# A change to a kernel

A Trainium2 kernel in raw Bass. Each change is traced through the code before it is run; then its result is given, and at the end why.

## The inputs

From the reference program:

~~~python
D_MODEL = 1024
BATCH = 1
SEQ = 256
DEPTH = 2
HEAD_DIM = 64
HEADS_A = 8
HEADS_B = 8
HEADS_C = 8
WIDTH = HEADS_A * HEAD_DIM
N_BRANCH = 3
ROPE_DIM = HEAD_DIM // 4
ROPE_THETA = 500000.0
MOBA_BLOCK = 256
MOBA_TOPK = 3
MOBA_Q_CHUNK = 32
IDX_HEADS = 8
IDX_DIM = 64
DSA_TOPK_MAX = 256
Q_BLOCK = 128
RMS_EPS = 1e-6
SECTION_SIZES = (
    WIDTH, WIDTH, WIDTH, WIDTH,
    WIDTH, WIDTH, WIDTH, WIDTH,
    WIDTH, WIDTH, WIDTH, WIDTH,
    IDX_HEADS * IDX_DIM, IDX_DIM, IDX_HEADS,
    HEADS_C,
    N_BRANCH * D_MODEL,
)
D_IN = sum(SECTION_SIZES)
SPLIT_POINTS = tuple(int(v) for v in np.cumsum(SECTION_SIZES)[:-1])
GRID_W = 64
CTX_LEN = 256
N_FOURIER_GROUPS = 4
FOURIER_GROUP_DIM = D_MODEL // 8
FOURIER_WIDTH = N_FOURIER_GROUPS * FOURIER_GROUP_DIM
N_SGU_HEADS = 4
SGU_HEAD_DIM = D_MODEL // 8
SGU_WIDTH = N_SGU_HEADS * SGU_HEAD_DIM
CHUNK = 128
EVEN_IN_WIDTH = FOURIER_WIDTH + 2 * SGU_WIDTH
EVEN_OUT_WIDTH = FOURIER_WIDTH + SGU_WIDTH
NA_HEADS = 16
def setup_inputs(seed=0):
    out = dict(first_inputs(seed))
    for name, value in second_inputs(seed + 1).items():
        if name != "x":
            out[name + "_2"] = value
    return out
def setup_inputs(seed=0):
    import zlib
    import numpy as np
    out = dict(_drawn_inputs(seed))
    spreads = {}
    factors = {'norm_gain': 3.842,
     'even_b_s_2': 3.418,
     'odd_q_g_2': 8.0,
     'odd_k_g_2': 8.0,
     'odd_rpb_2': 38.052,
     'ffn_conv_b_2': 8.0}
    for name, (base, spread) in spreads.items():
        noise = np.random.default_rng([zlib.crc32(name.encode()), seed]).standard_normal(out[name].shape)
        drawn = base * np.exp(spread * noise) if base else spread * noise
        out[name] = __import__('jax').numpy.asarray(drawn.astype(out[name].dtype))
    for name, factor in factors.items():
        out[name] = (out[name] * factor).astype(out[name].dtype)
    return out
~~~

## The kernel

This version passes the check below. Parts that the changes do not touch are left out, as marked.

~~~python
from contextlib import ExitStack
import numpy as np
import concourse.bass as bass
from concourse import mybir
F32 = mybir.dt.float32
F32R = mybir.dt.float32r
ALU = mybir.AluOpType
ACT = mybir.ActivationFunctionType
AX = mybir.AxisListType
P = 128
D = 1024
KC = D // P
# ... lines 13 to 25 left out
NEG = -1.0e30
FILL = -3.0e38
TAKEN = -3.4e38
# ... lines 29 to 39 stand in the diff
for _name, _count in (("norm_gain", 16), ("final_gain", 8), ("norm1", 16), ("norm2", 16), ("conv_w", 132),
                      ("conv_b", 44), ("c", 8), ("c_ctx", 8), ("q_g", 1), ("k_g", 1), ("pad", 6), ("ada_b", 96)):
    ROWS[_name] = _n
    _n += _count
VROWS = 384
assert _n <= VROWS
def constants():
# ... lines 47 to 56 left out
    t["rope"] = np.stack([rc, rs], 1)
    tri = (np.arange(2)[None, :, None] * P + i[:, None, None]) >= np.arange(SEQ)[None, None, :]
    t["causal"] = np.where(tri, 0.0, NEG).astype(np.float32)
    upto = (np.arange(2)[None, :, None] * P + i[:, None, None]) <= np.arange(SEQ)[None, None, :]
    t["upto"] = upto.astype(np.float32)
    pick = np.zeros((P, 8), np.float32)
# ... lines 63 to 69 stand in the diff
    s = 1.0 / np.sqrt(SEQ * P)
    ts = np.stack([np.cos(a) * s, -np.sin(a) * s], 1).astype(np.float32)
    t["dft_t"] = np.ascontiguousarray(ts.reshape(2, P, 2, SEQ).transpose(1, 0, 2, 3))
    heads = (np.arange(16)[None, None, :] == 2 * np.arange(KC)[None, :, None] + (i // 64)[:, None, None])
    t["head_sum"] = heads.astype(np.float32)
    t["head_spread"] = np.ascontiguousarray(heads.transpose(2, 1, 0)).astype(np.float32)
    col = np.arange(64)
# ... lines 77 to 86 left out
        self.part = "start"
        self.layer = 0
    def step(self, *names):
        self.count[self.part] += 1
        for name in names:
            self.names[(self.part, name)] = self.count[self.part]
        return 1
# ... lines 94 to 109 left out
    def at(self, name, before=False):
        if before and self.part == "layer":
            return self.layer * self.total("layer") + (self.total("start") + self.known.get(("layer", name), 0))
        for part in (self.part, "layer", "start"):
            if (part, name) in self.known and not (before and part == "end"):
                return self.value(part, self.known[(part, name)])
        assert not self.known, name
        return 1
# ... lines 118 to 122 left out
def layer_units():
# ... lines 124 to 126 left out
    for n in range(3):
        for half in range(2):
            units += [("gate", n * 4 + half * 2), ("gate", n * 4 + half * 2 + 1), ("branch", n * 2 + half)]
    units += [("out", i) for i in range(4)]
    return units
BATCHES = [(x, qt, hg) for x in "iabc" for qt in range(2) for hg in range(2)]
def layer_order():
# ... lines 134 to 148 stand in the diff
                order.append(("turn", k - 1, 1))
            if k < len(BATCHES):
# ... lines 151 to 166 left out
        if n == 43:
            order.append(("merged",))
# ... lines 169 to 177 stand in the diff
assert len(UNITS) % SLOTS == 0
JOBS = {}
for _kind, _i in UNITS:
    for _j in range(2 if _kind == "branch" else 1):
        JOBS[(_kind, _i, _j)] = len(JOBS)
assert len(JOBS) % BANKS == 0
JOB_AT = {n: job for job, n in JOBS.items()}
def end_order():
    order = [("final norm",), ("ctx",)]
    def all_squares(tag):
        order.extend(("squares", tag, c) for c in range(KC))
        order.extend(("sums", tag, c) for c in range(KC))
    def units(kind, n):
        for i in range(n):
            order.append(("unit", kind, i))
# ... lines 193 to 198 left out
        for grp in range(2):
# ... lines 200 to 232 left out
    for kind in ("nk", "nv"):
# ... lines 234 to 252 left out
    return 1 if kind in ("nq", "wo", "up1", "down0", "down1") else 2
END_JOBS = {}
for _kind, _i in END_UNITS:
    for _j in range(end_jobs(_kind)):
# ... lines 257 to 259 left out
    if kind in ("f", "u", "vs", "nq", "nk", "nv"):
        return "act"
    return "dve"
def evacuator(kind):
    return "dve" if kind in ("branch", "out", "ga", "gb", "gc") else "act"
def mod_col(part):
    return part * KC
def program(nc, ins, out, known):
    with ExitStack() as ctx:
        at = [DMA_SCRATCH]
        def sb(name, shape, dt=F32, offset=None):
            size = 4 * int(np.prod(shape[1:]))
            if offset is None:
                offset = at[0]
                at[0] += (size + 31) // 32 * 32
            return nc.alloc_sbuf_tensor_at(name, shape, dt, offset=offset)
        def bank(name, shape):
            return ctx.enter_context(nc.psum_tensor(name, shape, F32))
        def sem(name):
# ... lines 279 to 290 stand in the diff
        h_hi = sb("h_hi", [P, KC, SEQ], F32R)
        h_lo = sb("h_lo", [P, KC, SEQ], F32R)
# ... lines 293 to 316 left out
        branch_y = turned[:, 0:2, :]
        pick = sb("pick", [P, 8])
# ... lines 319 to 326 stand in the diff
        w_f = sb("w_f", [P, 2, 16])
        f_abs = sb("f_abs", [P, 2, 8])
# ... lines 329 to 335 left out
        s_f = sb("s_f", [P, 2, KC])
        used1 = at[0]
        at[0] = base
# ... lines 339 to 393 left out
        assert used1 <= SBUF_BYTES, used1
        banks_g = bank("banks_g", [P, BANKS, 512])
        bank_g = [banks_g[:, i, :] for i in range(BANKS)]
        bank_s = bank("bank_s", [P, 4, SEQ])
        bank_t = bank("bank_t", [P, 4, P])
        bank_o = bank("bank_o", [P, 512])
# ... lines 400 to 405 stand in the diff
        stored = sem("stored")
        ctx_loaded = sem("ctx_loaded")
        end_loaded = sem("end_loaded")
        odd_loaded = sem("odd_loaded")
        bias_loaded = [sem(f"bias_loaded{n}") for n in range(3)]
        sp_passed, dve_passed, pe_passed = sem("sp_passed"), sem("dve_passed"), sem("pe_passed")
        pe_, act_, dve_, pool_ = (Steps(known.get(n)) for n in ("pe", "act", "dve", "pool"))
        every = (pe_, act_, dve_, pool_)
        def enter(part, layer=0):
# ... lines 415 to 421 left out
        for u, (kind, i) in enumerate(END_UNITS):
# ... lines 423 to 442 left out
        def _(sp):
            enter("start")
            sp.dma_start(ident[:, :], ins["ident"]).then_inc(x_loaded, 16)
            sp.dma_start(vec_in, ins["vectors"].rearrange("(a p) f -> p a f", p=P)).then_inc(x_loaded, 16)
            sp.dma_start(x_in, ins["x"][0].rearrange("(t p) f -> p t f", p=P)).then_inc(x_loaded, 16)
            with sp.Fori(0, DEPTH) as layer:
                enter("layer", layer)
                w_in_l = ins["w_in"][bass.ds(layer, 1)].rearrange("l (c p) n -> (l p) c n", p=P)
                def columns(c0, n):
                    return w_in_l[:, :, c0:c0 + n]
                sp.wait_ge(pe_steps, pe_.at("small", before=True))
                for d0, c0, n in ((0, K_IDX0, 64), (64, K_IDX0, 80)):
# ... lines 455 to 464 stand in the diff
                        n, half = divmod(i, 2)
                        src = ins["w_branch"][bass.ds(layer, 1), n].rearrange("l (c p) n -> (l p) c n", p=P)[
                            :, :, half * 512:half * 512 + 512]
# ... lines 468 to 477 stand in the diff
                            src = columns(MERGE0 + i * 256, 256)
                        elif kind == "qi":
                            src = columns(Q_IDX0 + i * 256, 256)
                        else:
# ... lines 482 to 497 stand in the diff
                    src = ins["w_up"][int(kind[2])].rearrange("(c p) (g n) -> p c g n", p=P, g=2)
                    for gv in range(2):
                        sp.dma_start(slot.rearrange("p (c g n) -> p c g n", c=KC, g=2)[:, :, gv, :],
                                     src[:, :, gv, i * P:i * P + P]).then_inc(raw_loaded[u % SLOTS], 16)
                    continue
                if kind in ("down0", "down1"):
                    grp, m = divmod(i, KC)
                    rows = slice(grp * (D_FF // 2), (grp + 1) * (D_FF // 2))
                    src = ins["w_down"][int(kind[4]), rows, m * P:m * P + P].rearrange("(c p) n -> p c n", p=P)
                    dst = slot[:, 0:FC // 2 * P].rearrange("p (c n) -> p c n", c=FC // 2)
                else:
# ... lines 509 to 512 left out
                    src = ins[name].rearrange("(c p) n -> p c n", p=P)[:, :, c0 + i * 256:c0 + i * 256 + 256]
                sp.dma_start(dst, src).then_inc(raw_loaded[u % SLOTS], 16)
            sp.wait_ge(act_steps, act_.at("out1"))
            sp.dma_start(out.rearrange("o (t p) f -> p (o t) f", p=P), out_sb[:, :, :]).then_inc(stored, 16)
            sp.wait_ge(stored, 16)
        @block.tensor
        def _(pe):
            enter("start")
            pe.sem_inc(pe_steps, pe_.total("layer") or 1)
            pe.wait_ge(x_loaded, 16 * 3)
            for b in range(4):
                for j in range(2):
                    for t in range(2):
                        dst = [bank_s[:, 0:2, :], bank_s[:, 2:4, :], bank_o[:, :].rearrange("p (j t) -> p j t", j=2),
                               bank_m[:, :].rearrange("p (j t) -> p j t", j=2)][b][:, j, t * P:t * P + P]
                        last = nc.tensor.transpose(dst, x_in[:, t, (2 * b + j) * P:(2 * b + j + 1) * P], ident[:, :])
                last.then_inc(pe_steps, pe_.step(f"x turned{b}"))
            for a in range(3):
                last = nc.tensor.transpose(bank_t[:, a, :], vec_in[:, a, :], ident[:, :])
            last.then_inc(pe_steps, pe_.step("vec turned"))
            def sum_squares():
                pe.wait_ge(dve_steps, dve_.at("mod now", before=True) if pe_.part == "layer" else dve_.at("mod now"))
                for t in range(2):
                    for j in range(2):
                        last = nc.tensor.matmul(bank_m[:, SUM_COL + t:SUM_COL + t + 1],
                                                qk[1][:, j, t * P:t * P + P], ones[:, 0:1],
                                                start=j == 0, stop=j == 1)
# ... lines 540 to 545 stand in the diff
                u = 0
                bank_m_read = []
                for what, *arg in ORDER:
# ... lines 549 to 559 stand in the diff
                        if kind in ("qi", "qa") and i == 0:
                            need.append("h lo1")
                        if kind == "branch" and i % 2 == 0:
                            need.append(f"o lo{7 + 4 * (i // 2)}")
                        if kind == "out" and i == 0:
                            need.append("merged lo1")
                        for j in range(2 if kind == "branch" else 1):
                            k = JOBS[(kind, i, j)]
                            gb = bank_g[k % BANKS]
                            b3 = (k - BANKS) % len(JOBS)
                            who = evacuator(JOB_AT[b3][0])
                            if who == "dve":
                                need.append(("<" if k < BANKS else "") + f"empty{b3}")
                            else:
                                pe.wait_ge(act_steps, act_.at(f"empty{b3}", before=k < BANKS))
# ... lines 575 to 587 stand in the diff
                                        for n, (a, w) in enumerate(((h_lo, wh), (h_hi, wl), (h_hi, wh))):
                                            last = nc.tensor.matmul(ov[:, t, :], a[:, c, t * P:t * P + P], w[:, c, :],
                                                                    start=c == 0 and n == 0,
                                                                    stop=c == KC - 1 and n == 2)
                            else:
                                ov = gb[:, :].rearrange("p (m t) -> p m t", m=2)
                                ah, al, a0 = (o_hi, o_lo, 4 * (i // 2)) if kind == "branch" else (h_hi, h_lo, 0)
                                for m in range(2):
                                    m0 = j * 256 + m * P
                                    for c in range(kcs):
                                        for n, (w, a) in enumerate(((wl, ah), (wh, al), (wh, ah))):
                                            last = nc.tensor.matmul(ov[:, m, :], w[:, c, m0:m0 + P], a[:, a0 + c, :],
                                                                    start=c == 0 and n == 0,
# ... lines 601 to 606 stand in the diff
                        if i == 0:
# ... lines 608 to 615 stand in the diff
                        pe.wait_ge(dve_steps, dve_.at("token rstd"))
                        for t in range(2):
                            last = nc.tensor.matmul(bank_o[:, t * P:t * P + P],
# ... lines 619 to 622 left out
                    elif what == "small":
                        pe.wait_ge(small_loaded, layer * 32 + 32)
                        pe.wait_ge(act_steps, act_.at("root"))
                        for c in range(KC):
                            pe.wait_ge(dve_steps, dve_.at(f"h{c}"))
                            pe.sem_inc(pe_passed, 1)
# ... lines 629 to 648 left out
                    elif what == "scores":
# ... lines 650 to 652 left out
                        need = ["<masked15"] if k == 0 else [f"masked{k - 1}"] if k > 4 else []
# ... lines 654 to 658 left out
                        else:
                            qs = ks = qk[SETS[x]]
                            kc = 4
                            if x == "c":
                                pe.wait_ge(act_steps, act_.latest(f"empty{JOBS[('kc', 1, 0)]}", "csum"))
# ... lines 664 to 709 left out
            for what, *arg in END:
                if what == "unit":
# ... lines 712 to 718 left out
                    wh = w_hi[:, st, 0:kcs * wide].rearrange("p (c n) -> p c n", c=kcs)
                    wl = w_lo[:, st, 0:kcs * wide].rearrange("p (c n) -> p c n", c=kcs)
# ... lines 721 to 746 left out
                    if (kind, i) in (("vs", 0), ("up0", 0), ("up1", 0)):
# ... lines 748 to 753 left out
                        for c in range(KC):
                            pe.wait_ge(dve_steps, dve_.at(a_ready[c]))
                            for j, m in pieces:
                                gb = bank_g[END_JOBS[(kind, i, j)] % BANKS]
# ... lines 758 to 773 left out
                    for j in range(end_jobs(kind)):
                        k = END_JOBS[(kind, i, j)]
                        bank_empty(k)
                        gb = bank_g[k % BANKS]
# ... lines 778 to 866 left out
                elif what == "qk sum":
                    x, half = arg
                    src = qk_sq[:, :, :].rearrange("p a (b t) -> p (a b) t", b=2) if x == "q" else qk_sq
# ... lines 870 to 886 left out
                elif what == "near scores":
# ... lines 888 to 891 left out
                    if b == 0:
                        pe.wait_ge(act_steps, act_.at(f"empty{END_JOBS[('nv', 3, 1)]}"))
# ... lines 894 to 900 left out
                elif what == "near turn":
                    b, = arg
                    pe.wait_ge(dve_steps, dve_.at(f"near probs{b}"))
                    for hf in range(2):
# ... lines 905 to 911 left out
                        last.then_inc(pe_steps, pe_.step(f"near turn{b} {hf}"))
                elif what == "near values":
# ... lines 914 to 916 left out
                    if b >= 2:
                        pe.wait_ge(dve_steps, dve_.at(f"near lo{b - 2}"))
# ... lines 919 to 925 left out
                elif what == "finish":
                    pe.wait_ge(dve_steps, dve_.at(f"empty{len(END_JOBS) - 1}"))
# ... lines 928 to 936 left out
        def _(act):
            enter("start")
            act.sem_inc(act_steps, act_.total("layer") or 1)
            act.dma_start(rope[:, :, :], ins["rope"]).then_inc(consts_loaded, 16)
# ... lines 941 to 947 stand in the diff
            for b in range(4):
                act.wait_ge(pe_steps, pe_.at(f"x turned{b}"))
                src = [bank_s[:, 0:2, :], bank_s[:, 2:4, :], bank_o[:, :].rearrange("p (j t) -> p j t", j=2),
                       bank_m[:, :].rearrange("p (j t) -> p j t", j=2)][b]
                nc.scalar.activation(x_t[:, 2 * b:2 * b + 2, :], src, ACT.Copy).then_inc(act_steps, act_.step("x"))
# ... lines 953 to 959 left out
            nc.scalar.activation(vec[:, :].rearrange("p (a b) -> p a b", a=3), bank_t[:, 0:3, :], ACT.Copy
                                 ).then_inc(act_steps, act_.step("vec"))
# ... lines 962 to 971 stand in the diff
                    act.wait_ge(raw_loaded[u % SLOTS], loaded(u, layer))
                    act.wait_ge(pe_steps, pe_.at(f"unit{(u - SLOTS) % len(UNITS)}", before=u < SLOTS))
                    nc.scalar.activation(w_hi[:, u % SLOTS, :], raw[:, u % SLOTS, :], ACT.Copy
                                         ).then_inc(act_steps, act_.step(f"hi{u}"))
                u = 0
                for what, *arg in ORDER:
                    if what == "unit":
# ... lines 979 to 981 left out
                        for j in range(2 if kind == "branch" else 1):
                            k = JOBS[(kind, i, j)]
                            gb = bank_g[k % BANKS][:, :].rearrange("p (m t) -> p m t", m=2)
# ... lines 985 to 991 left out
                            elif kind == "gate":
                                if i == 0:
                                    act.wait_ge(dve_steps, dve_.at("rope kb"))
                                if i >= 2:
                                    act.wait_ge(dve_steps, dve_.at(f"empty{JOBS[('branch', (i - 2) // 2, i % 2)]}"))
                                dst = gates[:, i % 2, :, :]
                            elif kind[0] == "g":
# ... lines 999 to 1011 stand in the diff
                            if kind[0] == "g":
                                nc.scalar.activation(dst, gb, ACT.Tanh, scale=0.5).then_inc(
                                    act_steps, act_.step(f"tanh{k}", f"empty{k}"))
# ... lines 1015 to 1020 stand in the diff
                        squares(i)
                    elif what == "norm":
                        act.wait_ge(pe_steps, pe_.at("sumsq"))
                        nc.scalar.activation(token_root1[:, :], bank_m[:, SUM_COL:SUM_COL + 2], ACT.Sqrt,
                                             scale=1.0 / D, bias=eps[:, 0:1]).then_inc(act_steps, act_.step("root"))
                        for half in range(2):
                            c = slice(4 * half, 4 * half + 4)
                            act.wait_ge(dve_steps, dve_.at(f"h{4 * half + 3}"))
                            nc.scalar.activation(h_hi[:, c, :], h[:, c, :], ACT.Copy
                                                 ).then_inc(act_steps, act_.step(f"h hi{half}"))
# ... lines 1031 to 1042 left out
                    elif what == "csum":
# ... lines 1044 to 1046 left out
                        nc.scalar.activation(csum_q[:, :, :], bank_o[:, 32:48].rearrange("p (a b) -> p a b", a=2),
                                             ACT.Copy).then_inc(act_steps, act_.step("csum"))
# ... lines 1049 to 1087 left out
            def high(u):
                n = size(END_UNITS[u][0])
                act.wait_ge(raw_loaded[u % SLOTS], end_value[u])
                act.wait_ge(pe_steps, pe_.at(f"unit{len(UNITS) - SLOTS + u if u < SLOTS else u - SLOTS}",
                                             before=u < SLOTS))
# ... lines 1093 to 1099 left out
            def load_bias(n):
                qt, h4 = divmod(n, 4)
                for r in range(2):
                    src = bass.AP(ins["rpb"].tensor, ((2 * qt + r) * 16 + 4 * h4) * 4 * 31, [[1, 64], [31, 16], [1, 64]])
# ... lines 1104 to 1118 left out
            for what, *arg in END:
                if what == "unit":
# ... lines 1121 to 1141 left out
                    for j in range(end_jobs(kind)):
# ... lines 1143 to 1146 left out
                        gb = bank_g[k % BANKS]
                        fn = ACT.Copy
                        src = gb[:, :]
# ... lines 1150 to 1155 left out
                        elif kind == "vs":
                            fn = ACT.Gelu_apprx_tanh
                            src = gb.rearrange("p (t n) -> p t n", t=2)
                            dst = v_s[:, 2 * j:2 * j + 2, i * 256:i * 256 + 256]
                        elif kind == "nq":
                            src = gb.rearrange("p (m t) -> p m t", m=2)
# ... lines 1162 to 1166 left out
                        else:
                            src = gb.rearrange("p (t n) -> p t n", t=2)
# ... lines 1169 to 1171 left out
                elif what == "flush":
                    ly, grp = arg
                    silu(ly, grp * (FC // 2) + FC // 2 - 1)
                    hidden_high(ly, grp * (FC // 2) + FC // 2 - 1)
                elif what == "ctx":
                    for b in range(4):
                        act.wait_ge(pe_steps, pe_.at(f"ctx turned{b}"))
                        src = [bank_s[:, 0:2, :], bank_s[:, 2:4, :], bank_o[:, :].rearrange("p (j t) -> p j t", j=2),
# ... lines 1180 to 1182 left out
                elif what == "squares":
                    tag, c = arg
                    kind, per = {"01": ("eo", 2), "10": ("down0", 1), "11": ("wo", 2)}.get(tag, (None, 1))
                    if kind:
                        i = c // per + (KC if kind == "down0" else 0)
                        job = END_JOBS[(kind, i, c % 2 if kind == "eo" else 0)]
# ... lines 1189 to 1196 left out
                elif what in ("final norm", "mod norm"):
# ... lines 1198 to 1210 left out
                    for c in range(KC):
# ... lines 1212 to 1220 left out
                        for s_ in range(tiles // 2):
                            t = slice(s_ * SEQ, s_ * SEQ + SEQ)
                            nc.scalar.activation(h2[:, c, t], h2[:, c, t], ACT.Identity,
                                                 scale=m_gain[:, c, s_:s_ + 1],
# ... lines 1225 to 1249 left out
                elif what == "qk squares":
# ... lines 1251 to 1257 left out
                    if x == "q":
                        src = q_n[:, 4 * half:4 * half + 4, :]
                        dst = qk_sq[:, 2 * half:2 * half + 2, :].rearrange("p a (b t) -> p (a b) t", b=2)
                    else:
                        act.wait_ge(pe_steps, pe_.at("sumsqk0" if half else "sumsqq1"))
                        src, dst = k_n[:, 4 * half:4 * half + 4, :], qk_sq[:, :, :]
# ... lines 1264 to 1272 left out
                elif what == "qk spread":
                    x, = arg
                    if x == "k":
                        act.wait_ge(pe_steps, pe_.at(f"job{END_JOBS[('nv', 3, 1)]}"))
# ... lines 1277 to 1287 left out
                elif what == "near turn":
                    b, = arg
                    for hf in range(2):
                        act.wait_ge(pe_steps, pe_.at(f"near turn{b} {hf}"))
                        src = bank_t[:, :, :] if hf == 0 else bank_m[:, :].rearrange("p (a b) -> p a b", a=4)
                        nc.scalar.activation(near_pt[:, b % 2, 2 * hf:2 * hf + 2, :, :].rearrange(
                            "p k e q -> p (k e) q"), src, ACT.Copy).then_inc(act_steps,
                                                                             act_.step(f"near turned{b} {hf}"))
                elif what == "near values":
# ... lines 1297 to 1300 left out
                    nc.scalar.activation(
                        f_hi[:, 0:4, :].rearrange("p a (b t) -> p (a b) t", b=2)[:, c, qt * P:qt * P + P],
                        ob[:, 0:P], ACT.Copy).then_inc(act_steps, act_.step(f"near hi{b}"))
                elif what == "finish":
                    for b in range(4):
                        t, c4 = divmod(b, 2)
                        act.wait_ge(pe_steps, pe_.at(f"finish{b}"))
                        src = bank_s[:, 2 * b:2 * b + 2, :].rearrange("p a b -> p (a b)") if b < 2 else (
                            bank_o[:, :] if b == 2 else bank_t[:, :, :].rearrange("p a b -> p (a b)"))
                        nc.scalar.activation(out_sb[:, t, 512 * c4:512 * c4 + 512], src, ACT.Copy
                                             ).then_inc(act_steps, act_.step("out", "out1"))
        @block.gpsimd
        def _(pool):
            enter("start")
            pool.sem_inc(pool_steps, pool_.total("layer") or 1)
# ... lines 1316 to 1335 stand in the diff
                    src = ki[:, :].rearrange("p (o t) -> p o t", o=1) if x == "ki" else (
                        qk[1][:, 0:4, :] if x == "qi" else
# ... lines 1338 to 1341 left out
                    else:
                        pool.wait_ge(act_steps, act_.at(f"empty{JOBS[(x, 1, 0)]}"))
                    pool.wait_ge(dve_steps, dve_.at(before, before=x == "ki"))
                    nc.gpsimd.tensor_tensor(scaled[:, 0:n, :], src, rope[:, 0:1, :].to_broadcast([P, n, SEQ]), ALU.mult
                                            ).then_inc(pool_steps, pool_.step("cos " + x))
                    before = "rope " + x
            enter("end")
            for what, *arg in END:
                if what == "near scores" and arg[0] % 2 == 0:
# ... lines 1351 to 1356 left out
                    ).then_inc(pool_steps, pool_.step(f"windowed{n}"))
# ... lines 1358 to 1362 left out
                for c in range(2, KC):
                    for s_ in range(n_s):
                        t = slice(s_ * SEQ, s_ * SEQ + SEQ)
                        nc.gpsimd.tensor_tensor(h2[:, c, t], x_streams[s_][:, c, :], m_rstd[:, t], ALU.mult
                                                ).then_inc(pool_steps, pool_.step(f"normed{tag} {c}"))
        @block.vector
        def _(dve):
            enter("start")
            dve.sem_inc(dve_steps, dve_.total("layer") or 1)
            own = lambda: dve.wait_ge(dve_steps, dve_.last())
            plain = lambda: dve.sem_inc(dve_passed, 1)
# ... lines 1374 to 1380 left out
            add_squares(3)
            dve.wait_ge(act_steps, act_.at("s tanh"))
# ... lines 1383 to 1401 stand in the diff
                                            ).then_inc(dve_steps, dve_.step(f"lo{u}"))
                own()
                nc.vector.tensor_copy(gain[:, :], vec[:, bass.ds(layer * KC + ROWS["norm_gain"], KC)]
                                      ).then_inc(dve_steps, dve_.step("gain"))
                nc.vector.tensor_copy(ada_bias[:, :], vec[:, bass.ds(layer * 48 + ROWS["ada_b"], 48)]
                                      ).then_inc(dve_steps, dve_.step("ada bias"))
                nc.vector.tensor_copy(fbias_now[:, :], fbias[:, bass.ds(layer, 1), :]
                                      ).then_inc(dve_steps, dve_.step("fbias"))
                def normalize(k):
# ... lines 1411 to 1416 left out
                    nc.vector.tensor_tensor(pb, pb, rowinv[:, :].rearrange("p (s o) -> p s o", o=1).to_broadcast(
                        [P, 4, nk]), ALU.mult).then_inc(dve_steps, dve_.step(f"probs{k}"))
                u = 0
                pending = None
                for what, *arg in ORDER:
                    if what == "unit":
# ... lines 1423 to 1428 left out
                        for j in range(2 if kind == "branch" else 1):
# ... lines 1430 to 1432 left out
                            gb = bank_g[k % BANKS][:, :].rearrange("p (m t) -> p m t", m=2)
                            dve.wait_ge(pe_steps, pe_.at(f"job{k}"))
                            if kind == "branch":
                                n, half = divmod(i, 2)
                                gt = gates[:, j, :, :]
                                dve.wait_ge(act_steps, act_.at(f"empty{JOBS[('gate', 2 * i + j, 0)]}"))
# ... lines 1439 to 1441 left out
                                nc.vector.scalar_tensor_tensor(dst, gt, 1.0, gb, ALU.add, ALU.mult).then_inc(
                                    dve_steps, dve_.step("y", *([] if n else [f"empty{k}"])))
                                if n:
                                    own()
                                    nc.vector.tensor_tensor(h[:, c:c + 2, :], h[:, c:c + 2, :], branch_y[:, :, :],
                                                            ALU.add).then_inc(dve_steps, dve_.step(f"empty{k}"))
# ... lines 1448 to 1822 left out
    parts = [inputs["norm_gain"], inputs["final_gain"], inputs["norm1_g_2"], inputs["norm2_g_2"],
             inputs["ffn_conv_w_2"], inputs["ffn_conv_b_2"], inputs["c_2"], inputs["c_ctx_2"],
             inputs["odd_q_g_2"], inputs["odd_q_g_2"], inputs["odd_k_g_2"], inputs["odd_k_g_2"],
             np.zeros(6 * P, np.float32), inputs["ada_b_2"]]
# ... lines 1827 to 1844 left out
        ins = {n: nc.dram_tensor(n, a.shape, mybir.dt.from_np(a.dtype), kind="ExternalInput").ap()
               for n, a in arrays.items()}
# ... lines 1847 to 1853 left out
~~~

## The check

Each version is built for the chip and then run in the instruction-level simulator with its race detector on. The run must end, and the outputs must be finite and agree with the reference within bounds. A version can fail by a data race, a semaphore race, a deadlock, NaN or inf, wrong values, a read of memory that it has not written, or a refusal by the build. The simulator fills memory that was never written with NaN and refuses most reads of bytes that still belong to an earlier tile.

## Change 1, to the kernel above

~~~diff
--- before.py
+++ after.py
@@ -29,11 +29,12 @@
 TOPK = 64
 DMA_SCRATCH = 16 * 1024
 SBUF_BYTES = 224 * 1024
-SLOTS = 3
+SLOTS = 4
 UNIT = 2048
 BANKS = 3
 ADA_COL = 256
 SUM_COL = 352
+ADA_UNITS = 24
 AHEAD = 2
 ROWS = {}
 _n = 0
@@ -63,7 +64,10 @@
     for h in range(8):
         pick[h, h] = pick[64 + h, h] = -1.0 / SCALE
     t["pick"] = pick
-    t["add_parts"] = np.tile(np.eye(2, dtype=np.float32), (2, 1))
+    parts = np.zeros((P, 2), np.float32)
+    for grp in range(4):
+        parts[32 * grp, 0] = parts[32 * grp + 1, 1] = 1.0
+    t["add_parts"] = parts
     c = np.outer(i, i).astype(np.float64) * (2 * np.pi / P)
     t["dft_c"] = np.concatenate([np.cos(c), np.sin(c)], 1).astype(np.float32)
     a = np.outer(np.arange(SEQ), np.arange(SEQ)).astype(np.float64) * (2 * np.pi / SEQ)
@@ -134,15 +138,17 @@
     order, ada = [], [0]
     def ada_unit(n=1):
         for _ in range(n):
-            order.append(("unit", "ada", ada[0]))
+            order.append(("ada", ada[0]))
             if ada[0]:
                 order.append(("ada turn", ada[0] - 1))
             ada[0] += 1
     order += [("norm",), ("small",)]
     for n, (kind, i) in enumerate(layer_units()):
         order.append(("unit", kind, i))
-        if (n % 2 == 1 and n < 43) or n in (43,):
+        if n % 2 == 0:
             ada_unit()
+        if n == 47:
+            order.append(("ada turn", ADA_UNITS - 1))
         k = (n - 2) // 2
         if n >= 2 and n % 2 == 0:
             if 4 <= k - 1 < len(BATCHES) and BATCHES[k - 1][1]:
@@ -169,9 +175,7 @@
         if n >= 44:
             order.append(("squares", n - 44))
             order.append(("sums", n - 44))
-    ada_unit(24 - ada[0])
-    order.append(("ada turn", 23))
-    assert ada[0] == 24
+    assert ada[0] == ADA_UNITS
     return order
 ORDER = layer_order()
 UNITS = [(kind, i) for what, *rest in ORDER if what == "unit" for kind, i in [rest]]
@@ -279,12 +283,13 @@
             return ctx.enter_context(nc.semaphore(name))
         raw = sb("raw", [P, SLOTS, UNIT])
         w_hi = sb("w_hi", [P, SLOTS, UNIT], F32R)
-        w_lo = sb("w_lo", [P, SLOTS, UNIT], F32R)
+        w_lo = sb("w_lo", [P, SLOTS, UNIT], F32R, offset=DMA_SCRATCH)
+        ada_raw = sb("ada_raw", [P, UNIT])
         ident = sb("ident", [P, P])
         ones = sb("ones", [P, P])
         vec = sb("vec", [P, VROWS])
         mod = sb("mod", [P, DEPTH, 48, 2])
-        s_parts = sb("s_parts", [P, KC, 4], F32R)
+        s_cols = sb("s_cols", [P, KC, 32])
         eps = sb("eps", [P, 1])
         x_t = sb("x_t", [P, KC, SEQ])
         base = at[0]
@@ -319,8 +324,8 @@
         gain = sb("gain", [P, KC])
         ada_bias = sb("ada_bias", [P, 48])
         mod_now = sb("mod_now", [P, 48, 2])
-        ada_row = sb("ada_row", [4, 2, 256])
-        add_parts = sb("add_parts", [4, 2])
+        ada_row = sb("ada_row", [P, 2, 256])
+        add_parts = sb("add_parts", [P, 2])
         token_rstd1 = sb("token_rstd1", [P, 2])
         fbias = sb("fbias", [P, DEPTH, 8])
         fbias_now = sb("fbias_now", [P, 8])
@@ -400,6 +405,7 @@
         bank_m = bank("bank_m", [P, 512])
         pe_steps, act_steps, dve_steps, pool_steps = (sem(f"{n}_steps") for n in ("pe", "act", "dve", "pool"))
         raw_loaded = [sem(f"raw_loaded{s}") for s in range(SLOTS)]
+        ada_loaded = sem("ada_loaded")
         x_loaded = sem("x_loaded")
         consts_loaded = sem("consts_loaded")
         small_loaded = sem("small_loaded")
@@ -455,10 +461,7 @@
                     sp.dma_start(w_small[:, :, d0:d0 + n], columns(c0, n)).then_inc(small_loaded, 16)
                 for u, (kind, i) in enumerate(UNITS):
                     before = (u - SLOTS) % len(UNITS)
-                    if UNITS[before][0] == "ada":
-                        sp.wait_ge(pool_steps, pool_.at(f"lo{before}", before=u < SLOTS))
-                    else:
-                        sp.wait_ge(dve_steps, dve_.at(f"lo{before}", before=u < SLOTS))
+                    sp.wait_ge(pe_steps, pe_.at(f"unit{before}", before=u < SLOTS))
                     sp.sem_inc(sp_passed, 1)
                     slot = raw[:, u % SLOTS, :]
                     if kind == "branch":
@@ -468,10 +471,7 @@
                         dst = slot.rearrange("p (c n) -> p c n", c=4)
                     else:
                         dst = slot.rearrange("p (c n) -> p c n", c=KC)
-                        if kind == "ada":
-                            src = ins["ada_w"][bass.ds(layer, 1)].rearrange("l (c p) n -> (l p) c n", p=P)[
-                                :, :, i * 256:i * 256 + 256]
-                        elif kind == "out":
+                        if kind == "out":
                             src = ins["w_out"][bass.ds(layer, 1)].rearrange("l (c p) n -> (l p) c n", p=P)[
                                 :, :, i * 256:i * 256 + 256]
                         elif kind == "gate":
@@ -482,16 +482,21 @@
                             section = "abc".index(kind[1]) * 4 + "qkvg".index(kind[0])
                             src = columns(section * WIDTH + i * 256, 256)
                     sp.dma_start(dst, src).then_inc(raw_loaded[u % SLOTS], 16)
+                    if u and u % 2 == 0 or u == len(UNITS) - 1:
+                        n = u // 2 if u % 2 else u // 2 - 1
+                        sp.wait_ge(pe_steps, pe_.at(f"ada{(n - 1) % ADA_UNITS}", before=n == 0))
+                        sp.sem_inc(sp_passed, 1)
+                        sp.dma_start(ada_raw[:, :].rearrange("p (c n) -> p c n", c=KC),
+                                     ins["ada_w"][bass.ds(layer, 1)].rearrange("l (c p) n -> (l p) c n", p=P)[
+                                         :, :, n * 256:n * 256 + 256]).then_inc(ada_loaded, 16)
             enter("end")
             sp.wait_ge(pe_steps, pe_.at("values15"))
             sp.dma_start(c_in[:, :, :], ins["ctx"][0].rearrange("(t p) f -> p t f", p=P)).then_inc(ctx_loaded, 16)
             for u, (kind, i) in enumerate(END_UNITS):
                 if u >= SLOTS:
-                    sp.wait_ge(dve_steps, dve_.at(f"lo{u - SLOTS}"))
-                elif UNITS[u - SLOTS][0] == "ada":
-                    sp.wait_ge(pool_steps, pool_.at(f"lo{len(UNITS) + u - SLOTS}", before=True))
+                    sp.wait_ge(pe_steps, pe_.at(f"unit{u - SLOTS}"))
                 else:
-                    sp.wait_ge(dve_steps, dve_.at(f"lo{len(UNITS) + u - SLOTS}", before=True))
+                    sp.wait_ge(pe_steps, pe_.at(f"unit{len(UNITS) + u - SLOTS}", before=True))
                 slot = raw[:, u % SLOTS, :]
                 cols = slice(i * 256, i * 256 + 256)
                 if kind in ("up0", "up1"):
@@ -540,6 +545,7 @@
                 last.then_inc(pe_steps, pe_.step("sumsq"))
             pe.wait_ge(consts_loaded, 16 * CONSTS)
             pe.wait_ge(pool_steps, pool_.at("ones"))
+            pe.wait_ge(act_steps, act_.at("s cols"))
             pe.wait_ge(dve_steps, dve_.at("added3"))
             with pe.Fori(0, DEPTH) as layer:
                 enter("layer", layer)
@@ -549,11 +555,7 @@
                     if what == "unit":
                         kind, i = arg
                         s = u % SLOTS
-                        need = []
-                        if kind == "ada":
-                            pe.wait_ge(pool_steps, pool_.at(f"lo{u}"))
-                        else:
-                            need.append(f"lo{u}")
+                        need = [f"lo{u}"]
                         kcs = 4 if kind == "branch" else KC
                         wh = w_hi[:, s, :].rearrange("p (c n) -> p c n", c=kcs)
                         wl = w_lo[:, s, :].rearrange("p (c n) -> p c n", c=kcs)
@@ -575,13 +577,7 @@
                             if need:
                                 pe.wait_ge(dve_steps, dve_.latest(*need))
                             need = []
-                            if kind == "ada":
-                                for c in range(KC):
-                                    for w in (wl, wh):
-                                        last = nc.tensor.matmul(gb[0:4, 0:256], s_parts[:, c, :], w[:, c, :],
-                                                                start=c == 0 and w is wl,
-                                                                stop=c == KC - 1 and w is wh)
-                            elif kind[0] == "v":
+                            if kind[0] == "v":
                                 ov = gb[:, :].rearrange("p (t n) -> p t n", t=2)
                                 for t in range(2):
                                     for c in range(KC):
@@ -601,6 +597,17 @@
                                                                     stop=c == kcs - 1 and n == 2)
                             last.then_inc(pe_steps, pe_.step(f"job{k}", f"unit{u}"))
                         u += 1
+                    elif what == "ada":
+                        i, = arg
+                        pe.wait_ge(ada_loaded, layer * (16 * ADA_UNITS) + 16 * (i + 1))
+                        pe.sem_inc(pe_passed, 1)
+                        pe.wait_ge(act_steps, act_.at(f"ada row{(i - 1) % ADA_UNITS}", before=i == 0))
+                        aw = ada_raw[:, :].rearrange("p (c n) -> p c n", c=KC)
+                        for c in range(KC):
+                            r = slice(32 * (c % 4), 32 * (c % 4) + 32)
+                            last = nc.tensor.matmul(bank_o[r, 256:512], s_cols[:, c, :], aw[:, c, :],
+                                                    start=c < 4, stop=c >= 4)
+                        last.then_inc(pe_steps, pe_.step(f"ada{i}"))
                     elif what == "ada turn":
                         i, = arg
                         pe.wait_ge(act_steps, act_.latest(f"ada row{i}", *bank_m_read))
@@ -608,8 +615,8 @@
                             pe.wait_ge(dve_steps, dve_.at("mod now", before=True))
                         for m in range(2):
                             n = ADA_COL + 4 * i + 2 * m
-                            last = nc.tensor.matmul(bank_m[:, n:n + 2], ada_row[0:4, i % 2, m * P:m * P + P],
-                                                    add_parts[0:4, :], start=True, stop=True)
+                            last = nc.tensor.matmul(bank_m[:, n:n + 2], ada_row[:, i % 2, m * P:m * P + P],
+                                                    add_parts[:, :], start=True, stop=True)
                         last.then_inc(pe_steps, pe_.step(f"ada turn{i}"))
                     elif what == "norm":
                         sum_squares()
@@ -941,7 +948,7 @@
             act.dma_start(causal[:, :, :], ins["causal"]).then_inc(consts_loaded, 16)
             act.dma_start(upto[:, :, :], ins["upto"]).then_inc(consts_loaded, 16)
             act.dma_start(pick[:, :], ins["pick"]).then_inc(consts_loaded, 16)
-            act.dma_start(add_parts[0:4, :], ins["add_parts"]).then_inc(consts_loaded, 16)
+            act.dma_start(add_parts[:, :], ins["add_parts"]).then_inc(consts_loaded, 16)
             act.dma_start(fbias[:, :, :].rearrange("p l h -> p (l h)"),
                          ins["forget_bias"].rearrange("(o l) h -> o (l h)", o=1).to_broadcast([P, DEPTH * 8])
                          ).then_inc(consts_loaded, 16)
@@ -962,10 +969,11 @@
             act.wait_ge(act_steps, act_.last())
             cc = vec[:, ROWS["c"]:ROWS["c"] + 16].rearrange("p (s c) -> p s c", s=2)
             nc.scalar.activation(s_f[:, :, :], cc, ACT.Tanh, scale=0.5).then_inc(act_steps, act_.step("s tanh"))
+            act.wait_ge(pool_steps, pool_.at("s cols"))
             act.wait_ge(dve_steps, dve_.at("s"))
             for s in range(2):
-                nc.scalar.activation(s_parts[:, :, s], s_f[:, s, :], ACT.Copy, scale=0.5
-                                     ).then_inc(act_steps, act_.step("s hi"))
+                nc.scalar.activation(s_cols[:, :, s], s_f[:, s, :], ACT.Copy, scale=0.5
+                                     ).then_inc(act_steps, act_.step("s cols"))
             with act.Fori(0, DEPTH) as layer:
                 enter("layer", layer)
                 def high(u):
@@ -999,13 +1007,6 @@
                                 if kind == "gc" and i == 0:
                                     act.wait_ge(dve_steps, dve_.at("gated7"))
                                 dst = g[SETS[kind[1]]][:, 2 * i:2 * i + 2, :]
-                            elif kind == "ada":
-                                act.wait_ge(pe_steps, pe_.at(f"job{k}"))
-                                if i >= 2:
-                                    act.wait_ge(pe_steps, pe_.at(f"ada turn{i - 2}"))
-                                nc.scalar.activation(ada_row[0:4, i % 2, :], bank_g[k % BANKS][0:4, 0:256], ACT.Copy
-                                                     ).then_inc(act_steps, act_.step(f"empty{k}", f"ada row{i}"))
-                                continue
                             else:
                                 continue
                             act.wait_ge(pe_steps, pe_.at(f"job{k}"))
@@ -1015,6 +1016,11 @@
                             else:
                                 nc.scalar.activation(dst, gb, ACT.Copy).then_inc(act_steps, act_.step(f"empty{k}"))
                         u += 1
+                    elif what == "ada":
+                        i, = arg
+                        act.wait_ge(pe_steps, pe_.at(f"ada{i}"))
+                        nc.scalar.activation(ada_row[:, i % 2, :], bank_o[:, 256:512], ACT.Copy
+                                             ).then_inc(act_steps, act_.step(f"ada row{i}"))
                     elif what == "squares":
                         i, = arg
                         act.wait_ge(dve_steps, dve_.at(f"empty{JOBS[('out', i, 0)]}"))
@@ -1316,20 +1322,12 @@
             nc.gpsimd.memset(eps[:, :], EPS).then_inc(pool_steps, pool_.step("eps"))
             nc.gpsimd.memset(ones[:, :], 1.0).then_inc(pool_steps, pool_.step("ones"))
             nc.gpsimd.memset(logf[:, :, :], 0.0).then_inc(pool_steps, pool_.step("logf"))
+            nc.gpsimd.memset(s_cols[:, :, :], 0.0).then_inc(pool_steps, pool_.step("s cols"))
             pool.wait_ge(consts_loaded, 16 * CONSTS)
             with pool.Fori(0, DEPTH) as layer:
                 enter("layer", layer)
                 before = "rope kb"
-                u = 0
                 for what, *arg in ORDER:
-                    if what == "unit":
-                        n = u + AHEAD
-                        u += 1
-                        if n < len(UNITS) and UNITS[n][0] == "ada":
-                            pool.wait_ge(act_steps, act_.at(f"hi{n}"))
-                            nc.gpsimd.tensor_tensor(w_lo[:, n % SLOTS, :], raw[:, n % SLOTS, :],
-                                                    w_hi[:, n % SLOTS, :].bitcast(F32), ALU.subtract
-                                                    ).then_inc(pool_steps, pool_.step(f"lo{n}"))
                     if what != "rope":
                         continue
                     x, = arg
@@ -1383,19 +1381,11 @@
             cc = vec[:, ROWS["c"]:ROWS["c"] + 16].rearrange("p (s c) -> p s c", s=2)
             nc.vector.scalar_tensor_tensor(s_f[:, :, :], s_f[:, :, :], 1.0, cc, ALU.add, ALU.mult
                                            ).then_inc(dve_steps, dve_.step("s"))
-            own()
-            dve.wait_ge(act_steps, act_.at("s hi"))
-            for s in range(2):
-                nc.vector.scalar_tensor_tensor(s_parts[:, :, 2 + s], s_f[:, s, :], 0.5,
-                                               s_parts[:, :, s].bitcast(F32), ALU.mult, ALU.subtract
-                                               ).then_inc(dve_steps, dve_.step("s split"))
             dve.wait_ge(pool_steps, pool_.at("logf"))
             dve.wait_ge(consts_loaded, 16 * CONSTS)
             with dve.Fori(0, DEPTH) as layer:
                 enter("layer", layer)
                 def low(u):
-                    if UNITS[u][0] == "ada":
-                        return
                     dve.wait_ge(act_steps, act_.at(f"hi{u}"))
                     nc.vector.tensor_tensor(w_lo[:, u % SLOTS, :], raw[:, u % SLOTS, :],
                                             w_hi[:, u % SLOTS, :].bitcast(F32), ALU.subtract
~~~

### Trace

1. Hunks in order.
   - SLOTS goes 3→4 and ADA_UNITS=24 is new. `add_parts` becomes [128,2].
   - `layer_order` emits `("ada", i)` at even n instead of ada units.
   - `w_lo` is placed at DMA_SCRATCH; `ada_raw` and `s_cols` [P,8,32] are new; `ada_row` and `add_parts` grow to 128 partitions; semaphore `ada_loaded` is new.
   - SP waits on PE units and issues the ada loads itself; its end waits follow the same form.
   - PE waits for `s cols`; ada matmuls write bank_o[:, 256:512] instead of bank_g; ada turn contracts over 128 rows.
   - ACT fills `s_cols` and copies ada rows from bank_o. Pool adds a memset and loses its lo work. DVE loses the s split and the ada skip.

2. Order and divisibility. Squares run at n=44..47 beside four out units, so there are 48 units: 48%4=0. Jobs are 48+6=54, and 54%3=0. Ada runs at n=0,2,…,46, which is 24 times; turn i-1 follows ada i, and turn 23 comes at n=47. The assert holds.

3. Does `w_lo` over `raw` lose data? `at` starts at DMA_SCRATCH and `raw` is the first `sb` call, so both start at one byte with equal size. `low(u)` computes raw − w_hi element over element at the same address, both fp32 width. This `tensor_tensor` has two SBUF inputs, and the Trainium skill's VectorE page gives it no 2-port mode, so the split-half overlap hazard does not apply. ACT has already read raw when `hi{u}` is met. The next load waits `pe_.at(f"unit{before}")`; PE had waited `lo{u}`. For u=4 the wait is unit0; for u=0 in layer 1 it is unit44 of layer 0. Closed.

4. In the end part, u<4 waits unit{48+u-4} with before=True, which `at` resolves in the layer part. u≥4 waits the end's own unit. ACT's `high` already uses these names. The lines of `loaded` and `end_value` are left out. Where `x_in` and `vec_in` lie is left out too, so an overlap with slot 0 at the start cannot be judged.

5. Space per partition: raw +8192, w_hi +8192, w_lo −24576, ada_raw +8192, giving 0. `s_cols` is 1024 against 128, so +896. The other rows keep their bytes per partition. The total cannot be formed.

6. Does the SP stream lock? After u=2 it issues ada 0, after u=4 ada 1, after u=46 ada 22, after u=47 ada 23. Ada n waits ada n-1, which PE reaches after unit 2n-2. Middle trip n=10: issued after load 22, which waited unit 18; ada 9 comes right after unit 18. PE's ada 10 follows unit 20, already loaded. Last: load 47 waits unit 43, and ada 23 waits ada 22 after unit 44. No cycle. ACT at unit u asks for raw u+2, and the ada waits before that load ask only for an ada after unit u-3 or earlier.

7. `ada_loaded`: PE waits layer·384+16(i+1). Layer 0 gives 16, 32, …, 384; layer 1 starts at 400. Each DMA is issued only after PE consumed the full count of the one before, so two in-flight DMAs never share the count. That also orders `ada_raw`: the overwrite waits `ada{n-1}`, PE's last read.

8. `s_cols`: Pool memsets it, ACT waits `pool_.at("s cols")` and DVE `s`, then writes columns 0 and 1; PE waits `act_.at("s cols")`. Columns 2..31 are zero. `s_cols[:, c, :]` is [128,32] and `aw` is [128,256], both fp32. The outputs sit at partitions 0, 32, 64 and 96, which the TensorE page requires of column tiles. start for c<4 clears only its quadrant; c+4 adds there. Row 32g holds stream 0 and 32g+1 stream 1, and `add_parts` picks exactly those. All 128 rows of the copied area are written before ACT reads. The arithmetic is right.

9. `ada_row` parity: the old wait on `ada turn{i-2}` is gone. PE issues turn i-2 just after ada i-1, before ada i, and matmuls complete in order, so `pe_.at(f"ada{i}")` implies it. Layer 1 rows 0 and 1 follow turns 22 and 23 likewise. Closed.

10. Bank_o as a shared bank. Previously ada wrote bank_g under the `empty` waits. Now PE writes bank_o in all four quadrants. Its waits are `ada_loaded` and `act_.at(f"ada row{(i - 1) % ADA_UNITS}")` only. Who else reads bank_o in a layer? The norm writes `bank_o[:, t * P...]`; `small` waits every `h{c}` before ada 0, so if DVE's h steps are its readers, that one closes. `csum` is read by ACT from `bank_o[:, 32:48]`. bank_t and bank_s have other work, so attention values are the likely remaining user, but those lines are left out.

11. Disjoint columns do not help: the Trainium skill's PSUM page says two engines on one bank and quadrant collide whatever the columns. The kernel respects this for bank_m, where `ada turn` waits `act_.latest(f"ada row{i}", *bank_m_read)`. The `ada` item has no such list for bank_o.

12. Could another wait order a bank_o reader before the next ada? Take a read placed after the ada at even n. PE next runs units n+1 and n+2, then ada. Unit n+2 waits `lo{n+2}`, which with AHEAD=2 DVE makes around unit n, and `empty` of a job about three back. Neither covers a read placed after unit n. ACT's row for n was also copied earlier in ACT's stream than a csum after it. Only waits in turn, scores or values items could cover it. Scores wait `masked{k-1}`, and score set c waits `csum`; the rest is left out.

13. The reverse direction: ACT reads row i from bank_o while PE goes on. Ada i+1 and turn i wait for the row, but a values or csum matmul between them got no new wait in the diff. It is safe if it already waits a later ACT step, such as a turned copy. Those lines are left out.

14. Removed blocks: Pool's `lo` and its waits vanish together with their users, the SP and PE waits on pool steps. `s split` had its user, `s_parts`, removed too.

15. Weighing. Slot aliasing, loads, counts, operands and arithmetic close. The riskiest new access is PE's write to bank_o[:, 256:512], guarded only by ACT's previous ada row while other readers use columns of the same bank. No printed line orders a bank_o reader placed after the previous ada row, and bank_m got such a wait. A pass stays possible if the omitted turn or values waits cover it. The forecast is a PSUM bank conflict on bank_o.

Verdict before the run: it fails with a data race (chance of passing: 43 in 100).

### Result

The version failed with a data race.

~~~text
PsumBankConflict: PSUM bank conflict (core 0): PE WRITE(bank_o) and the earlier DVE READ(bank_o) both use PSUM bank 6, partitions 0-31, and nothing orders them: the earlier instruction is DVE instruction #22 and engine PE is only synchronized with DVE instructions through #19.
Prior Instruction I-12426 : DVE TensorTensor out=[dt.float32@w_f_97_set+8:[[32, 128], [16, 2], [1, 8]]] in=[dt.float32@bank_o_set+8:[[512, 128], [16, 2], [1, 8]], dt.float32@fbias_now_96_set:[[8, 128], [0, 2], [1, 8]]] op=AluOpType.add  update:S[dve_steps]++1
Current Instruction I-1250 :  PE Matmult wait:S[act_steps]>=R[PE_tmp_1247] out=[dt.float32@bank_o_set+256:[[512, 32], [1, 256]]] in=[dt.float32@ada_raw_52_set:[[2048, 128], [1, 256]], dt.float32@s_cols_57_set:[[256, 128], [1, 32]]] start_tensor_calc=True stop_tensor_calc=False tile_size=(128, 32) tile_position=(0, 0) 
~~~

## Trying a fix

Steps 10 to 12 found it: the first ada matmul (columns 256 on, partitions 0-31) waits only on act_steps, while DVE #22 reads bank_o+8 into w_f and PE knows DVE through #19. A repair must own a bank; the bank_g rotation already waits every reader's `empty`.

~~~diff
--- before.py
+++ after.py
@@ -182,7 +182,9 @@
 assert len(UNITS) % SLOTS == 0
 JOBS = {}
-for _kind, _i in UNITS:
-    for _j in range(2 if _kind == "branch" else 1):
-        JOBS[(_kind, _i, _j)] = len(JOBS)
+for _what, *_rest in ORDER:
+    if _what in ("unit", "ada"):
+        _kind, _i = _rest if _what == "unit" else ("ada", _rest[0])
+        for _j in range(2 if _kind == "branch" else 1):
+            JOBS[(_kind, _i, _j)] = len(JOBS)
 assert len(JOBS) % BANKS == 0
 JOB_AT = {n: job for job, n in JOBS.items()}
@@ -602,11 +604,17 @@
                         pe.wait_ge(ada_loaded, layer * (16 * ADA_UNITS) + 16 * (i + 1))
                         pe.sem_inc(pe_passed, 1)
-                        pe.wait_ge(act_steps, act_.at(f"ada row{(i - 1) % ADA_UNITS}", before=i == 0))
+                        k = JOBS[("ada", i, 0)]
+                        gb = bank_g[k % BANKS]
+                        b3 = (k - BANKS) % len(JOBS)
+                        if evacuator(JOB_AT[b3][0]) == "dve":
+                            pe.wait_ge(dve_steps, dve_.at(f"empty{b3}", before=k < BANKS))
+                        else:
+                            pe.wait_ge(act_steps, act_.at(f"empty{b3}", before=k < BANKS))
                         aw = ada_raw[:, :].rearrange("p (c n) -> p c n", c=KC)
                         for c in range(KC):
                             r = slice(32 * (c % 4), 32 * (c % 4) + 32)
-                            last = nc.tensor.matmul(bank_o[r, 256:512], s_cols[:, c, :], aw[:, c, :],
+                            last = nc.tensor.matmul(gb[r, 0:256], s_cols[:, c, :], aw[:, c, :],
                                                     start=c < 4, stop=c >= 4)
-                        last.then_inc(pe_steps, pe_.step(f"ada{i}"))
+                        last.then_inc(pe_steps, pe_.step(f"job{k}", f"ada{i}"))
                     elif what == "ada turn":
                         i, = arg
@@ -1020,6 +1028,7 @@
                         i, = arg
                         act.wait_ge(pe_steps, pe_.at(f"ada{i}"))
-                        nc.scalar.activation(ada_row[:, i % 2, :], bank_o[:, 256:512], ACT.Copy
-                                             ).then_inc(act_steps, act_.step(f"ada row{i}"))
+                        k = JOBS[("ada", i, 0)]
+                        nc.scalar.activation(ada_row[:, i % 2, :], bank_g[k % BANKS][:, 0:256], ACT.Copy
+                                             ).then_inc(act_steps, act_.step(f"empty{k}", f"ada row{i}"))
                     elif what == "squares":
                         i, = arg
~~~

Each ada job now waits for the evacuation of the job three back, and the next job on its bank waits for ACT's row. Jobs become 54+24=78, divisible by 3; no SBUF is added. The new risk is a longer chain of empties, and left-out end waits that name the last layer jobs, now out 2, ada 23, out 3. A fault behind the first, in the aliased slots or left-out aliases, remains possible. A pass is likelier than not. Chance of passing: 72 in 100.

The patched version failed with a data race.

~~~text
RaceCondition: Single-core race (core 0)
READ(qk1_66) without proper synchronization with prior op WRITE(qk1_66) which is DVE instruction #261, but this READ is only synchronized with DVE instructions through #260.
Prior Instruction I-13746 : DVE TensorTensor wait:S[dve_steps]>=R[DVE_tmp_13743] out=[dt.float32@qk1_66_set:[[2048, 128], [1, 512]]] in=[dt.float32@qk1_66_set:[[2048, 128], [1, 512]], dt.float32@qk1_66_set+1536:[[2048, 128], [1, 512]]] op=AluOpType.add  update:S[dve_steps]++1
Current Instruction I-1115 :  PE Matmult wait:S[dve_steps]>=R[PE_tmp_1112] out=[dt.float32@bank_m_set+352:[[512, 128], [1, 1]]] in=[dt.float32@ones_54_set:[[128, 128], [1, 1]], dt.float32@qk1_66_set:[[2048, 128], [1, 128]]] start_tensor_calc=True stop_tensor_calc=False tile_size=(128, 128) tile_position=(0, 0) 
~~~

### A second try, on top of the first

The bank fault is gone; a fault it hid now shows. PE's matmul into bank_m column 352, which is SUM_COL, belongs to `sum_squares`. It reads `qk[1]`, which DVE #261 has just summed in place; PE has DVE through #260. Its only wait is on `mod now`, and that covers the squares only if DVE makes `mod now` after them. Before change 1, `("ada turn", 23)` was the last item of the order, behind every `("sums", ...)`. The change appends it at n == 47, ahead of that pass's `("squares", 3)` and `("sums", 3)`. DVE's handlers are left out; likely `mod now` follows turn 23 as #260 and the last addition is #261. The repair must put turn 23 last again, which serves both branches of `sum_squares` through the wait they already have.

~~~diff
--- before.py
+++ after.py
@@ -148,6 +148,4 @@
         if n % 2 == 0:
             ada_unit()
-        if n == 47:
-            order.append(("ada turn", ADA_UNITS - 1))
         k = (n - 2) // 2
         if n >= 2 and n % 2 == 0:
@@ -176,4 +174,5 @@
             order.append(("squares", n - 44))
             order.append(("sums", n - 44))
+    order.append(("ada turn", ADA_UNITS - 1))
     assert ada[0] == ADA_UNITS
     return order
~~~

With turn 23 behind the last sums, `mod now` counts the addition too, so the next norm's wait covers `qk[1]`. Ada stays at 24 and jobs at 78. Row 23 waits in its half of `ada_row`, which row 1 of the next layer overwrites only after turn 23. The risk left is the end part, whose slot reuse and bank waits are largely left out. A pass is likelier than not. Chance of passing: 75 in 100.

The patched version passed the check.

The pass confirms the two patches together; neither was run alone to a pass, and the patched version was not run on a chip. It cures both faults and keeps the change's four slots and separate ada loads. Given up are the place in `bank_o` and the earlier turn 23; ada and projection jobs again share the `bank_g` rotation. A wait in `sum_squares` for the last addition was another place to mend.

Corrections: the wait on act_steps is the one that the message prints on that matmul; the ada item has also waited for `ada_loaded` before it, and neither wait covers the DVE read. "A repair must own a bank" is too strong: waits on every other user of `bank_o` would also order it. "The repair must put turn 23 last again" is too strong as well: the wait in `sum_squares` named above would also order the read. That `mod now` follows turn 23 on DVE was a guess at left-out lines; the second message and the pass agree with it.

## Why change 1 failed

The rule in the message and in the Trainium skill's PSUM page goes by bank and quadrant, not by address, so spare columns give no protection. Before change 1 ada had entries in `JOBS`, and the `empty` waits of `bank_g` ordered it against each reader of its bank.

The second fault has another rule: of an engine's own work, a wait for one of its steps covers only what it did up to that step. With turn 23 last in the order, the wait for `mod now` also covered the last sums. Moving turn 23 ahead of them left the wait's text unchanged and took that cover away.

A chip would be exposed to the first fault too. The PSUM page measures a TensorE write overlapping a VectorE read in one bank and quadrant as `PSUM_COLLISION`, with mostly wrong data read. Whether these two would overlap in time was not measured.

The trace in hindsight. The forecast was right about the first fault. Steps 10 to 12 decided it. Step 10 guessed the partner, "attention values are the likely remaining user"; the message gives DVE's read into `w_f`, whose lines are left out. Step 12 is false in "Scores wait `masked{k-1}`": the printed list gives `<masked15` at k=0, nothing for k=1 to 4, and `masked{k-1}` only for k above 4. The first result settles the doubt whether an omitted wait covers that DVE read: none does. The reverse direction of step 13 stays untested; the patched version does not have it, because ada has left `bank_o`.

The trace missed the second fault. Step 2 notes that turn 23 "comes at n=47" and checks only the count; it does not ask which later wait relied on that turn being last, after the sums.

To carry over. When a change moves a matmul output into spare columns of a PSUM bank used elsewhere, check that every other engine's access to that bank and quadrant, earlier or later, is ordered against the matmul by a wait or a chain of waits, and not only the read of its own columns. When it moves an item earlier in the order, check which waits on that item's step also covered the work that used to come before it.
